# A change to a kernel

A Trainium2 kernel in Tile for eight cores. Each change is traced through the code before it is run; then its result is given, and at the end why.

## The inputs

From the reference program:

~~~python
D_MODEL = 1024
BATCH = 1
SEQ = 256
DEPTH = 1
HEAD_DIM = 64
N_HEADS = D_MODEL // 128
ATTN_WIDTH = N_HEADS * HEAD_DIM
Q_BLOCK = 128
CONV_WIDTH = D_MODEL // 2
CONV_K = 31
IN_COLS = 3 * ATTN_WIDTH + N_HEADS + 2 * CONV_WIDTH + 2 * D_MODEL
N_EXPERTS = 32
TOP_K = 4
EXPERT_FF = D_MODEL
SWIGLU_LIMIT = 7.0
SWIGLU_ALPHA = 1.702
GROUP_BLOCK = 128
PLE_DIM = 256
RMS_EPS = 1e-6
LN_EPS = 1e-5
NEG_INF = -1e30
kernel_name = "gated_fox_conformer_moe_block"
_drawn_inputs = setup_float32
def setup_float32(seed: int = 0) -> dict:
    key = jax.random.key(0)
    ks = jax.random.split(key, 32)
    L, D, E, F = DEPTH, D_MODEL, N_EXPERTS, EXPERT_FF
    f32 = jnp.float32
    def nrm(k, shape, fan_in):
        return jax.random.normal(k, shape, f32) * (fan_in ** -0.5)
    def gain(k, shape):
        return 1.0 + 0.05 * jax.random.normal(k, shape, f32)
    def small(k, shape):
        return 0.02 * jax.random.normal(k, shape, f32)
    return {
        "x": jax.random.normal(ks[0], (BATCH, SEQ, D), f32),
        "p": jax.random.normal(ks[1], (DEPTH, BATCH, SEQ, PLE_DIM), f32),
        "norm_mix": gain(ks[2], (L, D)),
        "w_in": nrm(ks[3], (L, D, IN_COLS), D),
        "b_forget": jax.random.uniform(ks[4], (L, N_HEADS), f32, 1.0, 6.0),
        "w_attn_out": nrm(ks[5], (L, ATTN_WIDTH, D), ATTN_WIDTH),
        "conv_w": nrm(ks[6], (L, CONV_K, CONV_WIDTH), CONV_K),
        "conv_b": small(ks[7], (L, CONV_WIDTH)),
        "conv_ln_g": gain(ks[8], (L, CONV_WIDTH)),
        "conv_ln_b": small(ks[9], (L, CONV_WIDTH)),
        "w_conv_out": nrm(ks[10], (L, CONV_WIDTH, D), CONV_WIDTH),
        "w_o": nrm(ks[11], (L, D, D), D),
        "norm_ffn": gain(ks[12], (L, D)),
        "w_router": nrm(ks[13], (L, D, E), D),
        "b_router": 0.01 * jax.random.normal(ks[14], (L, E), f32),
        "w_gate": nrm(ks[15], (L, E, D, F), D),
        "b_gate": small(ks[16], (L, E, F)),
        "w_up": nrm(ks[17], (L, E, D, F), D),
        "b_up": small(ks[18], (L, E, F)),
        "w_down": nrm(ks[19], (L, E, F, D), F),
        "b_down": small(ks[20], (L, E, D)),
        "norm_ple": gain(ks[21], (L, D)),
        "w_ple_gate": nrm(ks[22], (L, D, D), D),
        "w_ple_proj": nrm(ks[23], (L, PLE_DIM, D), PLE_DIM),
        "norm_final": gain(ks[24], (D,)),
    }
def setup_float32(seed=0):
    import zlib
    import numpy as np
    out = dict(_drawn_inputs(seed))
    spreads = {}
    factors = {'b_gate': 7.093, 'b_up': 8.0, 'b_down': 6.724, 'norm_ple': 6.775}
    for name, (base, spread) in spreads.items():
        noise = np.random.default_rng([zlib.crc32(name.encode()), seed]).standard_normal(out[name].shape)
        drawn = base * np.exp(spread * noise) if base else spread * noise
        out[name] = __import__('jax').numpy.asarray(drawn.astype(out[name].dtype))
    for name, factor in factors.items():
        out[name] = (out[name] * factor).astype(out[name].dtype)
    return out
def setup_inputs():
    return {k: jnp.asarray(v).astype(jnp.bfloat16) for k, v in setup_float32(0).items()}
~~~

## The kernel

This version passes the check below.

~~~python
from concourse import mybir
import concourse.bass as bass
_A = ("core_a", "core_b", "hbm")
BF = mybir.dt.bfloat16
HF = mybir.dt.float16
F32 = mybir.dt.float32
I32 = mybir.dt.int32
ALU = mybir.AluOpType
ACTF = mybir.ActivationFunctionType
AX = mybir.AxisListType
OVER = 64
C = 64
def input_shard_spec():
    return {
        "p": (None, None, _A, None),
        "w_attn_out": (None, None, _A),
        "conv_w": (None, None, _A),
        "conv_b": (None, _A),
        "conv_ln_g": (None, _A),
        "conv_ln_b": (None, _A),
        "w_conv_out": (None, None, _A),
        "w_o": (None, None, _A),
        "w_router": (None, _A, None),
        "w_gate": (None, _A, None, None),
        "b_gate": (None, _A, None),
        "w_up": (None, _A, None, None),
        "b_up": (None, _A, None),
        "w_down": (None, _A, None, None),
    }
def _rsqrt(nc, pool, x, shape, name, steps=2):
    v = nc.vector
    y = pool.tile(shape, F32, name=name + "_y")
    a = pool.tile(shape, F32, name=name + "_a")
    xh = pool.tile(shape, F32, name=name + "_h")
    v.tensor_scalar(out=y[:].bitcast(I32), in0=x.bitcast(I32), scalar1=-0.5, scalar2=float(0x5F3759DF), op0=ALU.mult, op1=ALU.add)
    v.tensor_scalar(out=xh[:], in0=x, scalar1=-0.5, scalar2=None, op0=ALU.mult)
    narrow = shape[1] <= 2
    for _ in range(steps):
        if narrow:
            for c in range(shape[1]):
                s = slice(c, c + 1)
                v.scalar_tensor_tensor(out=a[:, s], in0=y[:, s], scalar=xh[:, s], in1=y[:, s], op0=ALU.mult, op1=ALU.mult)
        else:
            v.tensor_tensor(out=a[:], in0=y[:], in1=y[:], op=ALU.mult)
            v.tensor_tensor(out=a[:], in0=a[:], in1=xh[:], op=ALU.mult)
        v.scalar_tensor_tensor(out=y[:], in0=a[:], scalar=1.5, in1=y[:], op0=ALU.add, op1=ALU.mult)
    return y
def _rsqrt_act(nc, y, x, bias, scale=1.0):
    nc.scalar.activation(out=y, in_=x, func=ACTF.Ln, scale=scale, bias=bias)
    nc.scalar.activation(out=y, in_=y, func=ACTF.Exp, scale=-0.5)
def kernel(tc, ins, outs):
    nc = tc.nc
    with tc.sbuf_pool(name="sb", bufs=1) as sb, tc.psum_pool(name="ps", bufs=1) as ps:
        _body(tc, nc, ins, outs, sb, ps)
def _body(tc, nc, ins, outs, sb, ps):
    v, act, pe, gp, sp = nc.vector, nc.scalar, nc.tensor, nc.gpsimd, nc.sync
    pid_sp = sp.partition_id()
    pid_v = v.partition_id()
    def T(shape, dt, name, **kw):
        return sb.tile(shape, dt, name=name, **kw)
    def bank(name, dt=F32, tag="mx"):
        return ps.tile([128, 512 if dt == F32 else 1024], dt, name=name, tag=tag, bufs=4 if tag == "mx" else 2)
    NB = 29
    def chunk(dt, name):
        return sb.tile([128, 8, 256], dt, name=name, tag="wch", bufs=NB)
    def scr(name, n=256):
        return sb.tile([128, n], F32, name=name, tag="scr", bufs=4)
    order = tc.manual_schedule(engines={v.engine, act.engine, pe.engine, gp.engine})
    order.__enter__()
    act.preload_act_table_set("natural_log_exp_and_others")
    X = ins["x"][0]
    W = ins["w_in"][0]
    wv_ = W.rearrange("(k p) c -> p k c", p=128)
    x_sb = chunk(BF, "x_sb")[:].rearrange("p a b -> p (a b)").rearrange("p (t d) -> p t d", t=2)
    rowa = T([8, 128], BF, "rowa")
    rowb = T([64, 128], BF, "rowb")
    rowc = T([32, 128], BF, "rowc")
    v.memset(rowb[:], 0.0)
    v.memset(rowc[:], 0.0)
    win1 = chunk(BF, "win1")
    win2 = chunk(BF, "win2")
    win3 = T([128, 8, 66], BF, "win3")
    bfg_b = T([128, 1], BF, "bfg_b")
    wmx = chunk(BF, "wmx")
    wac, wo = wmx[:, :, 0:128], wmx[:, :, 128:256]
    xc = T([128, 2, 128], BF, "xc")
    xv = X.rearrange("(s t b) d -> t s b d", s=8, t=2)
    wr = T([128, 32], BF, "wr")
    brb = T([128, 32], BF, "brb")
    ball = T([128, 128], BF, "ball")
    v.memset(ball[:], 0.0)
    bdn = T([32, 1024], BF, "bdn")
    pown = T([32, 256], BF, "pown")
    def dma(out, in_):
        return sp.dma_start(out=out, in_=in_)
    def wload(w_, dst, src, n):
        dma(w_[:, :, dst:dst + n], wv_[:, :, bass.ds(pid_sp * n + src, n)])
    dma(x_sb[:, 0, :], X[0:128, :])
    dma(rowa[:], ins["norm_mix"][0].rearrange("(k p) -> k p", p=128))
    dma(x_sb[:, 1, :], X[128:256, :])
    wload(win3, 64, 1536, 1)
    dma(bfg_b[:], ins["b_forget"][0, bass.ds(pid_sp, 1)].unsqueeze(0).broadcast_to([128, 1]))
    wload(win1, 192, 2056, 64)
    wload(win1, 128, 512, 64)
    dma(rowb[32:63, 0:64], ins["conv_w"][0])
    wload(win1, 64, 1544, 64)
    dma(rowb[25:26, 64:128], ins["conv_b"][0:1, :])
    wload(win1, 0, 0, 64)
    dma(rowb[26:27, 64:128], ins["conv_ln_g"][0:1, :])
    wload(win3, 0, 1024, 64)
    dma(rowb[27:28, 64:128], ins["conv_ln_b"][0:1, :])
    wload(win2, 0, 2568, 128)
    dma(rowc[24:25, :], ins["norm_ffn"][0:1, bass.ds(pid_sp * 128, 128)])
    wload(win2, 128, 3592, 128)
    dma(wr[:], ins["w_router"][0])
    dma(wac[0:64], ins["w_attn_out"][0].rearrange("(r d) c -> d r c", d=64))
    dma(brb[:], ins["b_router"][0:1, :].broadcast_to([128, 32]))
    dma(wac[64:128], ins["w_conv_out"][0].rearrange("(r d) c -> d r c", d=64))
    for t in range(2):
        dma(xc[:, t, :], xv[t, :, :, bass.ds(pid_sp * 128, 128)])
    dma(rowc[0:8, :], ins["norm_ffn"][0].rearrange("(k p) -> k p", p=128))
    dma(rowc[8:16, :], ins["norm_ple"][0].rearrange("(k p) -> k p", p=128))
    dma(rowc[16:24, :], ins["norm_final"].rearrange("(k p) -> k p", p=128))
    dma(wo, ins["w_o"][0].rearrange("(r d) c -> d r c", d=128))
    late = [
        (ball[0:32, :], ins["b_gate"][0].rearrange("e (k f) -> (e k) f", f=128)),
        (ball[32:64, :], ins["b_up"][0].rearrange("e (k f) -> (e k) f", f=128)),
        (bdn[:], ins["b_down"][0]),
        (pown[:], ins["p"][0, 0]),
    ]
    chunks = {}
    loads = []
    depth = [4]
    def pace(i):
        d = depth[0]
        if len(loads) >= d:
            tc.add_manual_dep(i.ins, loads[-d].ins.name, mybir.DependencyInfo(mybir.DependencyClass.Sync, mybir.DependencyReason.DATA), reason="pace")
        loads.append(i)
    def load_w(key, src):
        w = chunk(BF, "wch")
        sv = src.rearrange("(k p) c -> p k c", p=128)
        for q in range(2):
            pace(dma(w[:, q * 4:q * 4 + 4], sv[:, q * 4:q * 4 + 4]))
            if late:
                dma(*late.pop(0))
        chunks[key] = w
    def load_expert(e, n, cs):
        for c in cs:
            for m in n:
                load_w((m, e, c), ins[m][0, e, :, c * 256:(c + 1) * 256])
    id32 = T([128, 128], F32, "id32")
    gp.memset(id32[:], 1.0)
    gp.affine_select(out=id32[:], in_=id32[:], compare_op=ALU.is_equal, fill=0.0, base=0, pattern=[[-1, 128]], channel_multiplier=1)
    idb = T([128, 128], BF, "idb")
    gp.tensor_copy(idb[:], id32[:])
    idh = T([128, 128], HF, "idh")
    gp.tensor_copy(idh[:], id32[:])
    triw = T([128, 256], HF, "triw")
    gp.memset(triw[:], 1.0)
    gp.affine_select(out=triw[:, 0:128], in_=triw[:, 0:128], compare_op=ALU.is_ge, fill=0.0, base=0, pattern=[[1, 128]], channel_multiplier=-1)
    maskb = T([128, 128], BF, "maskb")
    gp.memset(maskb[:], 0.0)
    gp.affine_select(out=maskb[:], in_=maskb[:], compare_op=ALU.is_ge, fill=-1e30, base=0, pattern=[[-1, 128]], channel_multiplier=1)
    onesh = T([128, 128], HF, "onesh")
    v.memset(onesh[:], 1.0)
    onesb = T([128, 128], BF, "onesb")
    v.memset(onesb[:], 1.0)
    z2 = T([128, 288], HF, "z2")
    v.memset(z2[:], 0.0)
    eps = T([128, 1], F32, "eps")
    v.memset(eps[:], 1e-6)
    iota2 = T([128, 2, C], F32, "iota2")
    gp.iota(iota2[:], pattern=[[0, 2], [1, C]], base=1, channel_multiplier=0, allow_small_or_imprecise_dtypes=True)
    tril = T([128, 128], HF, "tril")
    gp.memset(tril[:], 1.0)
    gp.affine_select(out=tril[:], in_=tril[:], compare_op=ALU.is_gt, fill=0.0, base=0, pattern=[[1, 128]], channel_multiplier=-1)
    sel = T([128, 2, 32], HF, "sel")
    own = T([128, 2, 32], HF, "own")
    gp.memset(sel[:], 0.0)
    gp.memset(own[:], 0.0)
    l_ = T([128, 2, 40], F32, "l_")
    l2 = T([128, 2, 40], F32, "l2")
    gp.memset(l_[:], -3.0e38)
    top = T([128, 2, 8], F32, "top")
    t4 = T([128, 2, 8], F32, "t4")
    gp.memset(t4[:], -3.0e38)
    zb = T([128, 512], BF, "zb")
    v.memset(zb[:], 0.0)
    def warm(n):
        wb = bank("warm", tag="m")
        for _ in range(n):
            pe.matmul(wb[:], lhsT=onesb[:], rhs=zb[:], start=True, stop=True)
    id2 = T([128, 64], HF, "id2")
    v.tensor_tensor(out=id2[:], in0=id32[:, 0:64], in1=id32[:, 64:128], op=ALU.add)
    mine0 = T([128, 4], F32, "mine0")
    ev0 = T([128, 8, 4], F32, "ev0")
    mine1 = T([128, 256], HF, "mine1")
    ev1 = T([128, 8, 256], HF, "ev1")
    mine2 = T([128, 256], HF, "mine2")
    ev2 = T([128, 8, 256], HF, "ev2")
    mine3 = T([128, 2, 128], HF, "mine3")
    ev3 = T([128, 8, 2, 128], HF, "ev3")
    mine4 = T([128, 66], F32, "mine4")
    ev4 = T([128, 8, 66], F32, "ev4")
    ysend = T([128, 2, 1024], HF, "ysend")
    parts = ((0, 512), (512, 256), (768, 256))
    yrecv = [T([128, 2, n], HF, f"yrecv{i}") for i, (_, n) in enumerate(parts)]
    fin = T([128, 256], BF, "fin")
    finr = T([128, 8, 256], BF, "finr")
    recvs = [ev0[:], ev1[:], ev2[:], ev3[:], ev4[:], *[y[:] for y in yrecv], finr[:]]
    with tc.collective(replica_groups=[list(range(8))], shared_outs=recvs, sems=len(recvs) + 1) as cc:
        nsem = [0]
        def exch(out, in_, **kw):
            s = cc.sems[nsem[0]]
            nsem[0] += 1
            inc = cc.remote_dma_broadcast_einops(out, in_, remote_sem=s, **kw)
            cc.wait_inc(s, inc, acquire=[out])
            return cc.last_trigger
        warm(11)
        xn = chunk(HF, "xn")[:].rearrange("p a b -> p (a b)").rearrange("p (t d) -> p t d", t=2)
        ssx = T([128, 2, 2], F32, "ssx")
        for t in range(2):
            act.activation(out=xn[:, t, 0:512], in_=x_sb[:, t, 0:512], func=ACTF.Square, scale=1.0 / 32, accum_out=ssx[:, t, 0:1])
            v.tensor_tensor_reduce(out=xn[:, t, 512:1024], in0=x_sb[:, t, 512:1024], in1=x_sb[:, t, 512:1024], scale=1.0 / 1024, scalar=1e-6, op0=ALU.mult, op1=ALU.add, accum_out=ssx[:, t, 1:2])
        rx = T([128, 2], F32, "rx")
        for t in range(2):
            act.activation(out=rx[:, t:t + 1], in_=ssx[:, t, 0:1], func=ACTF.Ln, bias=ssx[:, t, 1:2])
        act.activation(out=rx[:], in_=rx[:], func=ACTF.Exp, scale=-0.5)
        b_ga = bank("b_ga", BF, tag="gu")
        pe.transpose(b_ga[:, 0:8], rowa[:], idb[0:8, 0:8])
        gmix = T([128, 8], F32, "gmix")
        v.tensor_copy(gmix[:], b_ga[:, 0:8])
        for h in range(2):
            for t in range(2):
                c = slice(h * 512, h * 512 + 512)
                v.tensor_scalar(out=xn[:, t, c], in0=x_sb[:, t, c], scalar1=rx[:, t:t + 1], scalar2=None, op0=ALU.mult)
        xnT = chunk(HF, "xnT")
        for k in range(8):
            b = bank("xtp", HF, tag="gu" if k % 2 else "m")
            for t in range(2):
                pe.transpose(b[:, t * 128:(t + 1) * 128], xn[:, t, k * 128:(k + 1) * 128], idh[:])
            if k % 2:
                act.activation(out=xnT[:, k, :], in_=b[:, 0:256], func=ACTF.Copy, scale=gmix[:, k:k + 1])
            else:
                v.tensor_scalar(out=xnT[:, k, :], in0=b[:, 0:256], scalar1=gmix[:, k:k + 1], scalar2=None, op0=ALU.mult)
        b_gb = bank("b_gb", BF, tag="m")
        pe.transpose(b_gb[:, 0:64], rowb[:], idb[0:64, 0:64])
        vec = T([128, 32], F32, "vec")
        v.tensor_copy(vec[:], b_gb[:, 0:32])
        hi = slice(64, 128)
        cbias = vec[hi, 25:26]
        ch = T([128, 2], F32, "ch")
        v.tensor_scalar(out=ch[hi], in0=vec[hi, 26:28], scalar1=0.5, scalar2=None, op0=ALU.mult)
        wT2 = T([128, 16], HF, "wT2")
        for s in range(2):
            v.tensor_scalar(out=wT2[s * 64:(s + 1) * 64, :], in0=b_gb[0:64, 32:64].rearrange("p (j s) -> p s j", s=2)[:, s, :], scalar1=0.5, scalar2=None, op0=ALU.mult)
        dg = T([128, 16, 64], HF, "dg")
        gp.tensor_tensor(out=dg[:], in0=id2[:].unsqueeze(1).broadcast_to([128, 16, 64]), in1=wT2[:].unsqueeze(2).broadcast_to([128, 16, 64]), op=ALU.mult)
        b_v = bank("b_v")
        b_kg = bank("b_kg")
        b_qa = bank("b_qa")
        b_g = bank("b_g")
        for t in range(2):
            for k in range(8):
                pe.matmul(b_v[:, 128 + t:129 + t], lhsT=xnT[:, k, t * 128:(t + 1) * 128], rhs=win3[:, k, 64:65], start=k == 0, stop=k == 7)
        for k in range(8):
            pe.matmul(b_kg[:, 0:256], lhsT=win1[:, k, 128:256], rhs=xnT[:, k, :], start=k == 0, stop=k == 7)
        for k in range(8):
            pe.matmul(b_qa[:, 0:256], lhsT=win1[:, k, 0:128], rhs=xnT[:, k, :], start=k == 0, stop=k == 7)
        bfg = T([128, 1], F32, "bfg")
        v.tensor_copy(bfg[:], bfg_b[:])
        fa = T([128, 2], F32, "fa")
        act.activation(out=fa[:], in_=b_v[:, 128:130], func=ACTF.Abs, bias=bfg[:])
        act.activation(out=fa[:], in_=fa[:], func=ACTF.Exp, scale=-1.0)
        act.activation(out=fa[:], in_=fa[:], func=ACTF.Ln, bias=1.0)
        nfl = T([128, 2], F32, "nfl")
        v.tensor_scalar(out=nfl[:], in0=b_v[:, 128:130], scalar1=-1.0, scalar2=bfg[:], op0=ALU.mult, op1=ALU.subtract)
        nlf = T([128, 2], F32, "nlf")
        v.scalar_tensor_tensor(out=nlf[:], in0=nfl[:], scalar=0.0, in1=fa[:], op0=ALU.max, op1=ALU.add)
        nl = T([128, 2, 2], HF, "nl")
        v.tensor_copy(nl[:, 0, :], nlf[:])
        v.tensor_tensor(out=nl[:, 1, :], in0=nlf[:], in1=nl[:, 0, :], op=ALU.subtract)
        tg = scr("tg")
        act.activation(out=tg[hi, :], in_=b_kg[hi, 0:256], func=ACTF.Tanh, scale=0.5)
        v.scalar_tensor_tensor(out=z2[hi, 29:285], in0=tg[hi, :], scalar=1.0, in1=b_qa[hi, 0:256], op0=ALU.add, op1=ALU.mult)
        v.tensor_copy(z2[0:64, 30:286], z2[hi, 29:285])
        qT = T([64, 256], HF, "qT")
        kT = T([64, 256], HF, "kT")
        act.activation(out=qT[:], in_=b_qa[0:64, 0:256], func=ACTF.Copy, scale=0.125)
        act.activation(out=kT[:], in_=b_kg[0:64, 0:256], func=ACTF.Copy)
        b_c = bank("b_c", tag="gu")
        for j in range(16):
            pe.matmul(b_c[hi, 0:256], lhsT=dg[:, j, :], rhs=z2[:, 2 * j:2 * j + 256], start=j == 0, stop=j == 15)
        zc = scr("zc")
        zs = T([128, 2, 256], HF, "zs")
        sqc = T([128, 256], BF, "sqc")
        act.activation(out=zc[hi], in_=b_c[hi, 0:256], func=ACTF.Identity, bias=cbias)
        act.activation(out=sqc[hi], in_=b_c[hi, 0:256], func=ACTF.Square, bias=cbias)
        v.tensor_scalar(out=zs[hi, 0, :], in0=b_c[hi, 0:256], scalar1=cbias, scalar2=None, op0=ALU.add)
        b_s = bank("b_s", tag="m")
        for t in range(2):
            pe.matmul(b_s[:, t:t + 1], lhsT=zs[hi, 0, t * 128:(t + 1) * 128], rhs=onesh[hi, 0:1], start=True, stop=True)
            pe.matmul(b_s[:, 2 + t:3 + t], lhsT=sqc[hi, t * 128:(t + 1) * 128], rhs=onesb[hi, 0:1], start=True, stop=True)
        v.tensor_copy(mine0[:], b_s[:, 0:4])
        exch(ev0[:], mine0[:], repeat="R p f -> S p R f")
        for t in range(2):
            for k in range(8):
                pe.matmul(b_v[:, t * 64:t * 64 + 64], lhsT=xnT[:, k, t * 128:(t + 1) * 128], rhs=win3[:, k, 0:64], start=k == 0, stop=k == 7)
        vt = T([128, 2, 64], HF, "vt")
        pt = T([128, 3, 128], HF, "pt")
        b_pt = bank("b_pt", HF, tag="m")
        sc = {}
        for i in (1, 0):
            n = 128 * (i + 1)
            s_ = sc[i] = bank(f"b_s{i}", tag="gu")
            pe.matmul(s_[:, 0:n], lhsT=qT[:, i * 128:(i + 1) * 128], rhs=kT[:, 0:n], start=True, stop=False, skip_group_check=True)
            for q in range(2):
                pe.matmul(s_[:, 0:n], lhsT=nl[:, q, 0:1].broadcast_to([128, 128]), rhs=triw[:, 0:n], start=False, stop=False, skip_group_check=True)
            if i:
                for q in range(2):
                    pe.matmul(s_[:, 128:256], lhsT=nl[:, q, 1:2].broadcast_to([128, 128]), rhs=triw[:, 0:128], start=False, stop=False, skip_group_check=True)
            pe.matmul(s_[:, n - 128:n], lhsT=idh[:], rhs=maskb[:], start=False, stop=True, skip_group_check=True)
        nm, pr, rs, rr, ph = {}, {}, {}, {}, {}
        for i in (1, 0):
            nm[i] = T([128, 1], F32, f"nm{i}")
            pr[i] = scr(f"pr{i}")
            rs[i] = T([128, 1], F32, f"rs{i}")
            rr[i] = T([128, 1], F32, f"rr{i}")
            ph[i] = T([128, 256], HF, f"ph{i}")
        def row_max(i):
            n = 128 * (i + 1)
            v.tensor_reduce(out=nm[i][:], in_=sc[i][:, 0:n], axis=AX.X, op=ALU.max, negate=True)
            act.activation(out=pr[i][:, 0:n], in_=sc[i][:, 0:n], func=ACTF.Exp, bias=nm[i][:], accum_out=rs[i][:])
        def scale_rows(i):
            n = 128 * (i + 1)
            v.tensor_scalar(out=ph[i][:, 0:n], in0=pr[i][:, 0:n], scalar1=rr[i][:], scalar2=None, op0=ALU.mult)
            for kt in range(i + 1):
                j = i + kt
                pe.transpose(b_pt[:, j * 128:(j + 1) * 128], ph[i][:, kt * 128:(kt + 1) * 128], idh[:])
        st = T([128, 4], F32, "st")
        mu = T([128, 2], F32, "mu")
        var = T([128, 2], F32, "var")
        zc2 = scr("zc2")
        v.tensor_copy(vt[:].rearrange("p t c -> p (t c)"), b_v[:, 0:128])
        row_max(1)
        v.tensor_reduce(out=st[:], in_=ev0[:].rearrange("p r c -> p c r"), axis=AX.X, op=ALU.add)
        row_max(0)
        v.scalar_tensor_tensor(out=var[:], in0=st[:, 0:2], scalar=1.0 / (512 * 512), in1=st[:, 0:2], op0=ALU.mult, op1=ALU.mult)
        v.reciprocal(rr[1][:], rs[1][:])
        v.scalar_tensor_tensor(out=var[:], in0=st[:, 2:4], scalar=1.0 / 512, in1=var[:], op0=ALU.mult, op1=ALU.subtract)
        scale_rows(1)
        v.tensor_scalar(out=var[:], in0=var[:], scalar1=0.0, scalar2=1e-5, op0=ALU.max, op1=ALU.add)
        v.reciprocal(rr[0][:], rs[0][:])
        v.tensor_scalar(out=mu[:], in0=st[:, 0:2], scalar1=1.0 / 512, scalar2=None, op0=ALU.mult)
        scale_rows(0)
        rl = _rsqrt(nc, sb, var[:], [128, 2], "rl")
        v.tensor_copy(pt[:].rearrange("p a b -> p (a b)"), b_pt[:, 0:384])
        b_o = bank("b_o", tag="m")
        pe.matmul(b_o[0:64, 0:128], lhsT=vt[:, 0, :], rhs=pt[:, 0, :], start=True, stop=True)
        pe.matmul(b_o[0:64, 128:256], lhsT=vt[:, 0, :], rhs=pt[:, 1, :], start=True, stop=False)
        pe.matmul(b_o[0:64, 128:256], lhsT=vt[:, 1, :], rhs=pt[:, 2, :], start=False, stop=True)
        act.activation(out=mine1[0:64, :], in_=b_o[0:64, 0:256], func=ACTF.Copy)
        exch(ev1[0:64], mine1[0:64], repeat="R p f -> S p R f")
        rs4 = T([128, 2, 2], F32, "rs4")
        v.tensor_copy(rs4[:, :, 0], rl[:])
        v.scalar_tensor_tensor(out=rs4[:, :, 1], in0=mu[:], scalar=-1.0, in1=rl[:], op0=ALU.mult, op1=ALU.mult)
        rsp = T([128, 2, 4], BF, "rsp")
        v.tensor_copy(rsp[:, 0, :], rs4[:].rearrange("p t q -> p (t q)"))
        v.tensor_tensor(out=rsp[:, 1, :], in0=rs4[:].rearrange("p t q -> p (t q)"), in1=rsp[:, 0, :], op=ALU.subtract)
        v.tensor_scalar(out=zc2[hi], in0=zc[hi], scalar1=ch[hi, 0:1], scalar2=None, op0=ALU.mult)
        b_l = bank("b_l", tag="gu")
        for tq in range(4):
            for q in range(2):
                pe.matmul(b_l[:, tq * 128:(tq + 1) * 128], lhsT=rsp[:, q, tq:tq + 1].broadcast_to([128, 128]), rhs=idb[:], start=q == 0, stop=q == 1)
        blv = b_l[:].rearrange("p (t q c) -> p t q c", t=2, q=2)
        def halves(a):
            return a.rearrange("p (t c) -> p t c", t=2)
        sh2 = scr("sh2")
        act.activation(out=halves(sh2[hi]), in_=blv[hi, :, 1, :], func=ACTF.Identity, scale=ch[hi, 0:1], bias=ch[hi, 1:2])
        v.tensor_tensor(out=halves(zc2[hi]), in0=blv[hi, :, 0, :], in1=halves(zc2[hi]), op=ALU.mult)
        v.tensor_tensor(out=zc2[hi], in0=zc2[hi], in1=sh2[hi], op=ALU.add)
        act.activation(out=sh2[hi], in_=zc2[hi], func=ACTF.Tanh)
        v.scalar_tensor_tensor(out=mine1[hi], in0=sh2[hi], scalar=1.0, in1=zc2[hi], op0=ALU.add, op1=ALU.mult)
        exch(ev1[hi], mine1[hi], repeat="R p f -> S p R f")
        for j in range(2):
            for k in range(8):
                pe.matmul(b_g[:, j * 256:(j + 1) * 256], lhsT=win2[:, k, j * 128:(j + 1) * 128], rhs=xnT[:, k, :], start=k == 0, stop=k == 7)
        sg = T([128, 512], F32, "sg")
        act.activation(out=sg[:], in_=b_g[:], func=ACTF.Tanh, scale=0.5)
        b_xt = bank("b_xt", BF, tag="m")
        for t in range(2):
            pe.transpose(b_xt[:, t * 128:(t + 1) * 128], xc[:, t, :], idb[:])
        xcT = scr("xcT")
        act.activation(out=xcT[:], in_=b_xt[:, 0:256], func=ACTF.Copy)
        b_gc = bank("b_gc", BF, tag="m")
        pe.transpose(b_gc[:, 0:32], rowc[:], idb[0:32, 0:32])
        vec2 = T([128, 32], F32, "vec2")
        act.activation(out=vec2[:], in_=b_gc[:, 0:32], func=ACTF.Copy)
        gffn, gple, gfin, gown = vec2[:, 0:8], vec2[:, 8:16], vec2[:, 16:24], vec2[:, 24:25]
        wrg = T([128, 32], HF, "wrg")
        v.tensor_scalar(out=wrg[:], in0=wr[:], scalar1=gown, scalar2=None, op0=ALU.mult)
        m32 = T([128, 32], F32, "m32")
        v.tensor_reduce(out=m32[:], in_=id32[:].rearrange("p (r b) -> p b r", r=4), axis=AX.X, op=ALU.add)
        s32 = T([128, 16], F32, "s32")
        v.tensor_reduce(out=s32[:], in_=id32[:].rearrange("p (r b) -> p b r", r=8), axis=AX.X, op=ALU.add)
        for t in range(2):
            v.tensor_copy(sel[:, t, t * 16:(t + 1) * 16], s32[:])
            v.tensor_copy(own[:, t, t * 16:(t + 1) * 16], id32[:, bass.ds(pid_v * 16, 16)])
        act.preload_act_table_set("natural_log_exp_and_others")
        b_a = bank("b_a")
        b_cc = bank("b_cc")
        for r in range(8):
            pe.matmul(b_a[:, 0:256], lhsT=wac[0:64, r, :], rhs=ev1[0:64, r, :], start=r == 0, stop=r == 7)
        warm(4)
        for r in range(8):
            pe.matmul(b_cc[:, 0:256], lhsT=wac[64:128, r, :], rhs=ev1[64:128, r, :], start=r == 0, stop=r == 7)
        ma = scr("ma")
        mc = scr("mc")
        v.scalar_tensor_tensor(out=ma[:], in0=sg[:, 0:256], scalar=1.0, in1=b_a[:, 0:256], op0=ALU.add, op1=ALU.mult)
        v.scalar_tensor_tensor(out=mc[:], in0=sg[:, 256:512], scalar=1.0, in1=b_cc[:, 0:256], op0=ALU.add, op1=ALU.mult)
        v.tensor_tensor(
            out=mine2[:].rearrange("p (t s b) -> p s t b", s=8, t=2),
            in0=ma[:].rearrange("p (s t b) -> p s t b", s=8, t=2),
            in1=mc[:].rearrange("p (s t b) -> p s t b", s=8, t=2),
            op=ALU.add,
        )
        exch(ev2[:], mine2[:], repeat="R p f -> S p R f")
        warm(12)
        b_ht = bank("b_ht")
        for r in range(8):
            pe.matmul(b_ht[:, 0:256], lhsT=wo[:, r, :], rhs=ev2[:, r, :], start=r == 0, stop=r == 7)
        b_h = bank("b_h")
        for t in range(2):
            for r in range(8):
                pe.matmul(b_h[:, t * 128:(t + 1) * 128], lhsT=ev2[:, r, t * 128:(t + 1) * 128], rhs=wo[:, r, :], start=r == 0, stop=r == 7)
        hcT = T([128, 256], HF, "hcT")
        v.scalar_tensor_tensor(out=hcT[:], in0=b_ht[:, 0:256], scalar=0.5, in1=xcT[:], op0=ALU.mult, op1=ALU.add)
        sqh = T([128, 256], BF, "sqh")
        act.activation(out=sqh[:], in_=hcT[:], func=ACTF.Square)
        b_r = bank("b_r", tag="m")
        for t in range(2):
            pe.matmul(b_r[:, 2 + t * 32:34 + t * 32], lhsT=hcT[:, t * 128:(t + 1) * 128], rhs=wrg[:], start=True, stop=True)
            pe.matmul(b_r[:, t:t + 1], lhsT=sqh[:, t * 128:(t + 1) * 128], rhs=onesb[:, 0:1], start=True, stop=True)
        v.tensor_copy(mine4[:], b_r[:, 0:66])
        exch(ev4[:], mine4[:], repeat="R p f -> S p R f")
        v.scalar_tensor_tensor(out=mine3[:], in0=b_h[:, 0:256].rearrange("p (t c) -> p t c", t=2), scalar=0.5, in1=xc[:], op0=ALU.mult, op1=ALU.add)
        exch(ev3[:], mine3[:], repeat="R p t f -> S p R t f")
        lg = T([128, 66], F32, "lg")
        v.tensor_reduce(out=lg[:, 0:2], in_=ev4[:, :, 0:2].rearrange("p r c -> p c r"), axis=AX.X, op=ALU.add)
        rh = T([128, 2], F32, "rh")
        _rsqrt_act(nc, rh[:], lg[:, 0:2], eps[:], 1.0 / 1024)
        v.tensor_reduce(out=lg[:, 2:66], in_=ev4[:, :, 2:66].rearrange("p r c -> p c r"), axis=AX.X, op=ALU.add)
        hs = T([128, 8, 2, 128], HF, "hs")
        for t in range(2):
            v.scalar_tensor_tensor(out=l_[:, t, 0:32], in0=lg[:, 2 + t * 32:34 + t * 32], scalar=rh[:, t:t + 1], in1=brb[:], op0=ALU.mult, op1=ALU.add)
        for t in range(2):
            v.max(top[:, t, :], l_[:, t, 0:32])
        v.tensor_copy(t4[:, :, 0:4], top[:, :, 0:4])
        for t in range(2):
            v.match_replace(l2[:, t, :], t4[:, t, :], l_[:, t, :], -2.0e38)
        mloc = T([128, 2, 4], HF, "mloc")
        v.tensor_tensor(out=mloc[:], in0=l2[:, :, bass.ds(pid_v * 4, 4)], in1=l_[:, :, bass.ds(pid_v * 4, 4)], op=ALU.not_equal)
        warm(12)
        b_p = bank("b_p", tag="gu")
        pe.matmul(b_p[:, 0:4], lhsT=tril[:], rhs=mloc[:, 0, :], start=True, stop=True)
        pe.matmul(b_p[:, 4:8], lhsT=onesh[:], rhs=mloc[:, 0, :], start=True, stop=False)
        pe.matmul(b_p[:, 4:8], lhsT=tril[:], rhs=mloc[:, 1, :], start=False, stop=True)
        act.activation(out=hs[:, :, 0, :], in_=ev3[:, :, 0, :], func=ACTF.Copy, scale=rh[:, 0:1])
        pos = T([128, 2, 4], F32, "pos")
        v.scalar_tensor_tensor(out=pos[:].rearrange("p t e -> p (t e)"), in0=b_p[:, 0:8], scalar=1.0, in1=mloc[:].rearrange("p t e -> p (t e)"), op0=ALU.add, op1=ALU.mult)
        pg = T([128, 2, 4, C], HF, "pg")
        for t in range(2):
            v.tensor_tensor(
                out=pg[:, t], in0=iota2[:, 0, :].unsqueeze(1).broadcast_to([128, 4, C]),
                in1=pos[:, t, :].unsqueeze(2).broadcast_to([128, 4, C]), op=ALU.is_equal,
            )
        v.tensor_scalar(out=hs[:, :, 1, :], in0=ev3[:, :, 1, :], scalar1=rh[:, 1:2], scalar2=None, op0=ALU.mult)
        xg = T([128, 8, 4 * C], HF, "xg")
        for k in range(8):
            b = bank("b_xg")
            for t in range(2):
                pe.matmul(b[:, 0:256], lhsT=hs[:, k, t, :], rhs=pg[:, t].rearrange("p e c -> p (e c)"), start=t == 0, stop=t == 1)
            if k % 2:
                act.activation(out=xg[:, k, :], in_=b[:, 0:256], func=ACTF.Copy, scale=gffn[:, k:k + 1])
            else:
                v.tensor_scalar(out=xg[:, k, :], in0=b[:, 0:256], scalar1=gffn[:, k:k + 1], scalar2=None, op0=ALU.mult)
        pgT = T([128, 4, 2, 128], HF, "pgT")
        def make_pgt(e):
            b = bank("b_pgt", HF, tag="m")
            for t in range(2):
                pw = T([128, 2, C], HF, "pw", tag="pw", bufs=2)
                v.tensor_scalar(out=pw[:], in0=iota2[:], scalar1=pos[:, t, e:e + 1], scalar2=gloc[:, t, e:e + 1], op0=ALU.is_equal, op1=ALU.mult)
                pe.transpose(b[:, t * 128:(t + 1) * 128], pw[:].rearrange("p a c -> p (a c)"), idh[:])
            act.activation(out=pgT[:, e].rearrange("p t c -> p (t c)"), in_=b[:, 0:256], func=ACTF.Copy)
        def load_all(es):
            for e in es:
                if e == 2:
                    depth[0] = 6
                load_expert(e, ("w_gate", "w_up"), range(4))
                load_expert(e, ("w_down",), range(2 if e == 3 else 4))
        load_all((0, 1, 2))
        def load_ple(c):
            load_w(("ple", 0, c), ins["w_ple_gate"][0, :, c * 256:(c + 1) * 256])
        def load_rest():
            load_all((3,))
            depth[0] = 4
            wpp = chunk(BF, "wpp")[:].rearrange("p a b -> p (a b)").rearrange("p (t d) -> p t d", t=2)
            load_expert(3, ("w_down",), range(2, 4))
            pace(dma(wpp, ins["w_ple_proj"][0].rearrange("(k p) c -> p k c", p=128)))
            depth[0] = 3
            for c in range(3):
                load_ple(c)
            return wpp
        over_loads = []
        def behind(i):
            for o in over_loads:
                if o.ins.engine == i.ins.engine:
                    tc.add_manual_dep(i.ins, o.ins.name, mybir.DependencyInfo(mybir.DependencyClass.NoSync, mybir.DependencyReason.SCHED_ONLY), reason="flag first")
        def gate_up(e, hf):
            gu = ps.tile([128, 4, 2, C], F32, name="gu", tag="gu", bufs=2)
            for f in range(4):
                ft = hf * 4 + f
                cch, co = ft // 2, (ft % 2) * 128
                for q, n in enumerate(("w_gate", "w_up")):
                    r = q * 32 + e * 8 + ft
                    i = pe.matmul(gu[:, f, q, :], lhsT=ball[:], rhs=idh[:, r:r + 1].broadcast_to([128, C]), start=True, stop=False)
                    if f == q == 0:
                        behind(i)
                    for k in range(8):
                        pe.matmul(gu[:, f, q, :], lhsT=chunks[n, e, cch][:, k, co:co + 128], rhs=xg[:, k, e * C:(e + 1) * C], start=False, stop=k == 7)
            g1 = T([128, 4, C], F32, "g1", tag="g1", bufs=2)
            t1 = T([128, 4, C], F32, "t1", tag="t1", bufs=2)
            u1 = T([128, 4, C], F32, "u1", tag="u1", bufs=2)
            ht = T([128, 4, C], HF, "ht", tag="ht", bufs=4)
            fl = lambda a: a[:].rearrange("p a b -> p (a b)")
            behind(v.tensor_scalar(out=g1[:], in0=gu[:, :, 0, :], scalar1=7.0, scalar2=None, op0=ALU.min))
            behind(act.activation(out=t1[:], in_=g1[:], func=ACTF.Tanh, scale=0.851))
            v.tensor_scalar(out=u1[:], in0=gu[:, :, 1, :], scalar1=7.0, scalar2=-7.0, op0=ALU.min, op1=ALU.max)
            v.scalar_tensor_tensor(out=fl(u1), in0=fl(u1), scalar=1.0, in1=fl(g1), op0=ALU.add, op1=ALU.mult)
            v.scalar_tensor_tensor(out=fl(ht), in0=fl(t1), scalar=1.0, in1=fl(u1), op0=ALU.add, op1=ALU.mult)
            return ht
        ybk = {}
        def down(e, c, hts):
            b = bank("ye", tag="m")
            for f in range(4):
                for hf in range(2):
                    pe.matmul(b[hf * 64:(hf + 1) * 64, 0:256], lhsT=hts[hf][:, f, :], rhs=chunks["w_down", e, c][:, hf * 4 + f, :], start=f == 0, stop=f == 3)
            ye = T([128, 256], HF, "ye16", tag="ye16", bufs=3)
            act.activation(out=ye[:], in_=b[:, 0:256], func=ACTF.Copy)
            return ye
        def scatter(e, c, ye):
            for t in range(2):
                if (t, c // 2) not in ybk:
                    ybk[t, c // 2] = bank(f"y{t}{c // 2}")
                pe.matmul(ybk[t, c // 2][:, (c % 2) * 256:(c % 2 + 1) * 256], lhsT=pgT[:, e, t, :], rhs=ye[:], start=e == 0 and c % 2 == 0, stop=e == 3, skip_group_check=True)
        def overflow_pass():
            gfb = T([128, 2, 4], F32, "gfb")
            v.scalar_tensor_tensor(out=gfb[:], in0=pos[:], scalar=C + 0.5, in1=gloc[:], op0=ALU.is_gt, op1=ALU.mult)
            wbuf, xT, hT, yacc = finr, ev1, ev2, ysend
            v.memset(yacc[:], 0.0)
            b = bank("b_bT", tag="gu")
            pe.matmul(b[:, 0:64], lhsT=ball[:], rhs=idb[:, 0:64], start=True, stop=True)
            bT = T([128, 64], F32, "bT")
            v.tensor_copy(bT[:], b[:, 0:64])
            for k in range(8):
                b = bank("b_xT", HF, tag="m")
                for t in range(2):
                    pe.transpose(b[:, t * 128:(t + 1) * 128], hs[:, k, t, :], idh[:])
                v.tensor_scalar(out=xT[:, k, :], in0=b[:, 0:256], scalar1=gffn[:, k:k + 1], scalar2=None, op0=ALU.mult)
            def fetch(n, e, c):
                src = ins[n][0, bass.ds(e, 1), :, bass.ds(c * 256, 256)]
                act.dma_start(out=wbuf[:], in_=src.rearrange("o (k p) c -> p (o k) c", p=128))
            with tc.For_i(0, 4) as e:
                with tc.For_i(0, 4) as c:
                    gub = []
                    for n in ("w_gate", "w_up"):
                        fetch(n, e, c)
                        b = bank("b_gu", tag="gu")
                        for f in range(2):
                            for k in range(8):
                                pe.matmul(b[:, f * 256:(f + 1) * 256], lhsT=wbuf[:, k, f * 128:(f + 1) * 128], rhs=xT[:, k, :], start=k == 0, stop=k == 7)
                        gub.append(b)
                    for f in range(2):
                        cs = slice(f * 256, (f + 1) * 256)
                        g1 = T([128, 256], F32, "og1", tag="g1", bufs=2)
                        t1 = T([128, 256], F32, "ot1", tag="t1", bufs=2)
                        u1 = T([128, 256], F32, "ou1", tag="u1", bufs=2)
                        r = e * 8 + c * 2 + f
                        v.tensor_scalar(out=g1[:], in0=gub[0][:, cs], scalar1=bT[:, bass.ds(r, 1)], scalar2=7.0, op0=ALU.add, op1=ALU.min)
                        act.activation(out=t1[:], in_=g1[:], func=ACTF.Tanh, scale=0.851)
                        v.tensor_scalar(out=u1[:], in0=gub[1][:, cs], scalar1=bT[:, bass.ds(r + 32, 1)], scalar2=7.0, op0=ALU.add, op1=ALU.min)
                        v.tensor_scalar(out=u1[:], in0=u1[:], scalar1=-7.0, scalar2=1.0, op0=ALU.max, op1=ALU.add)
                        v.tensor_tensor(out=u1[:], in0=u1[:], in1=g1[:], op=ALU.mult)
                        v.scalar_tensor_tensor(out=hT[:, bass.ds(c * 2 + f, 1), :].rearrange("p o t -> p (o t)"), in0=t1[:], scalar=1.0, in1=u1[:], op0=ALU.add, op1=ALU.mult)
                with tc.For_i(0, 4) as c:
                    fetch("w_down", e, c)
                    for t in range(2):
                        b = bank("b_dn", tag="m")
                        for k in range(8):
                            pe.matmul(b[:, 0:256], lhsT=hT[:, k, t * 128:(t + 1) * 128], rhs=wbuf[:, k, :], start=k == 0, stop=k == 7)
                        ya = yacc[:, t, bass.ds(c * 256, 256)]
                        v.scalar_tensor_tensor(out=ya, in0=b[:, 0:256], scalar=gfb[:, t, bass.ds(e, 1)], in1=ya, op0=ALU.mult, op1=ALU.add)
            for t in range(2):
                for q in range(2):
                    pe.matmul(ybk[t, q][:], lhsT=idh[:], rhs=yacc[:, t, q * 512:(q + 1) * 512], start=False, stop=False, skip_group_check=True)
        def send(i):
            c0, n = parts[i]
            for t in range(2):
                o, src = ysend[:, t, c0:c0 + n], ybk[t, c0 // 512][:, c0 % 512:c0 % 512 + n]
                if t:
                    act.activation(out=o, in_=src, func=ACTF.Copy)
                else:
                    v.tensor_copy(o, src)
            return exch(yrecv[i][:], ysend[:, :, c0:c0 + n], rearrange="R (S b) t f -> S (R b) t f")
        def owner_terms():
            pownh = T([32, 256], HF, "pownh")
            gp.tensor_copy(pownh[:], pown[:])
            gh = T([128, 2, 32], HF, "gh")
            gp.tensor_copy(gh[:], gate[:])
            b_gt = bank("b_gt", tag="m")
            for t in range(2):
                pe.matmul(b_gt[0:32, 0:32], lhsT=gh[:, t, :], rhs=own[:, t, :], start=t == 0, stop=t == 1)
            gT = T([32, 32], HF, "gT")
            v.tensor_copy(gT[:], b_gt[0:32, 0:32])
            b_re = bank("b_re", tag="m")
            for k in range(8):
                for t in range(2):
                    pe.matmul(b_re[:, k * 32:(k + 1) * 32], lhsT=ev3[:, k, t, :], rhs=own[:, t, :], start=k == 0 and t == 0, stop=False, skip_group_check=True)
            for k in range(8):
                pe.matmul(b_re[:, k * 32:(k + 1) * 32], lhsT=bdn[:, k * 128:(k + 1) * 128], rhs=gT[:], start=False, stop=k == 7, skip_group_check=True)
            res = T([128, 256], HF, "res")
            act.activation(out=res[:], in_=b_re[:, 0:256], func=ACTF.Copy)
            b_pT = bank("b_pT", HF, tag="m")
            for k in range(2):
                pe.transpose(b_pT[:, k * 32:(k + 1) * 32], pownh[:, k * 128:(k + 1) * 128], idh[0:32, 0:32])
            pT = T([128, 2, 32], HF, "pT")
            v.tensor_copy(pT[:].rearrange("p a b -> p (a b)"), b_pT[:, 0:64])
            return res, pT
        for e in range(4):
            hts = [gate_up(e, 0)]
            if e == 0:
                nm8 = T([128, 2], F32, "nm8")
                v.tensor_scalar(out=nm8[:], in0=top[:, :, 0], scalar1=-1.0, scalar2=None, op0=ALU.mult)
                ex = T([128, 2, 32], F32, "ex")
                ex4 = T([128, 2, 4], F32, "ex4")
                den = T([128, 2], F32, "den")
                for t in range(2):
                    act.activation(out=ex4[:, t, :], in_=t4[:, t, 0:4], func=ACTF.Exp, bias=nm8[:, t:t + 1], accum_out=den[:, t:t + 1])
                    act.activation(out=ex[:, t, :], in_=l_[:, t, 0:32], func=ACTF.Exp, bias=nm8[:, t:t + 1])
                v.reciprocal(den[:], den[:])
                mask = T([128, 2, 32], F32, "mask")
                v.tensor_tensor(out=mask[:], in0=l2[:, :, 0:32], in1=l_[:, :, 0:32], op=ALU.not_equal)
                gate = T([128, 2, 32], F32, "gate")
                for t in range(2):
                    v.scalar_tensor_tensor(out=gate[:, t, :], in0=ex[:, t, :], scalar=den[:, t:t + 1], in1=mask[:, t, :], op0=ALU.mult, op1=ALU.mult)
                b_n = bank("b_n", tag="m")
                for t in range(2):
                    pe.matmul(b_n[:, 0:4], lhsT=onesh[:], rhs=mloc[:, t, :], start=t == 0, stop=t == 1)
                nmax = T([128, 1], F32, "nmax")
                v.tensor_reduce(out=nmax[:], in_=b_n[:, 0:4], axis=AX.X, op=ALU.max)
                ovf = T([128, 1], I32, "ovf")
                v.tensor_scalar(out=ovf[:], in0=nmax[:], scalar1=OVER + 0.5, scalar2=None, op0=ALU.is_gt)
                gloc = T([128, 2, 4], F32, "gloc")
                v.tensor_scalar(out=gloc[:], in0=gate[:, :, bass.ds(pid_v * 4, 4)], scalar1=0.5, scalar2=None, op0=ALU.mult)
            make_pgt(e)
            if e == 1:
                over_loads, (over,) = nc.values_load_multi_w_load_instructions(ovf[0:1, 0:1], min_val=0, max_val=1)
                tc.mark_branch_hint_location("over")
            hts.append(gate_up(e, 1))
            if e == 0:
                order.__exit__(None, None, None)
            if e < 3:
                yes = [down(e, 0, hts)]
                for c in range(4):
                    if c < 3:
                        yes.append(down(e, c + 1, hts))
                    scatter(e, c, yes[c])
            if e == 1:
                res, pT = owner_terms()
            if e == 2:
                with tc.If(over != 0, preferred_fallthrough_block=True, label="over"):
                    overflow_pass()
                wpp = load_rest()
        order = tc.manual_schedule(engines={v.engine, act.engine, pe.engine, gp.engine})
        order.__enter__()
        warm(3)
        for c in range(4):
            y = down(3, c, hts)
            warm(1)
            scatter(3, c, y)
            if c == 1:
                yT = ps.tile([128, 8, 32], F32, name="yT", tag="gu", bufs=2)
                pe.matmul(yT[:].rearrange("p k j -> p (k j)"), lhsT=idh[:], rhs=res[:], start=True, stop=False, skip_group_check=True)
            if c < 3:
                warm(1)
            if c:
                last = send(c - 1)
        act.preload_act_table_set("natural_log_exp_and_others")
        w = chunk(BF, "wch")
        chunks["ple", 0, 3] = w
        for q in range(2):
            i = dma(w[:, q * 4:q * 4 + 4], ins["w_ple_gate"][0, q * 512:q * 512 + 512, 768:1024].rearrange("(k p) c -> p k c", p=128))
            tc.add_manual_dep(i.ins, last.ins.name, mybir.DependencyInfo(mybir.DependencyClass.Sync, mybir.DependencyReason.DATA), reason="pace")
        b_pp = bank("b_pp", tag="m")
        for m in range(8):
            for k in range(2):
                pe.matmul(b_pp[:, m * 32:(m + 1) * 32], lhsT=wpp[:, k, m * 128:(m + 1) * 128], rhs=pT[:, k, :], start=k == 0, stop=k == 1)
        pp = T([128, 256], F32, "pp")
        act.activation(out=pp[:], in_=b_pp[:, 0:256], func=ACTF.Copy, scale=0.5)
        hpp = scr("hpp")
        sq = T([128, 8, 32], BF, "sq")
        hg = T([128, 8, 32], HF, "hg")
        b_ss = bank("b_ss")
        b_pg = bank("b_pg")
        def ple(m, ks):
            for k in ks:
                pe.matmul(b_pg[:, m * 32:(m + 1) * 32], lhsT=chunks["ple", 0, m // 2][:, k, (m % 2) * 128:(m % 2 + 1) * 128], rhs=hg[:, k, :], start=k == 0 and m == 0, stop=k == 7, skip_group_check=True)
        for i, (c0, n) in enumerate(parts):
            k0, k1 = c0 // 128, (c0 + n) // 128
            for k in range(k0, k1):
                for t in range(2):
                    pe.matmul(yT[:, k, :], lhsT=yrecv[i][:, t, (k - k0) * 128:(k - k0 + 1) * 128], rhs=sel[:, t, :], start=False, stop=t == 1, skip_group_check=True)
            act.activation(out=sq[:, k0:k1], in_=yT[:, k0:k1, :], func=ACTF.Square)
            v.tensor_tensor(out=hg[:, k0:k1], in0=yT[:, k0:k1, :], in1=gple[:, k0:k1].unsqueeze(2).broadcast_to([128, k1 - k0, 32]), op=ALU.mult)
            for k in range(k0, k1):
                pe.matmul(b_ss[:, 0:32], lhsT=onesb[:], rhs=sq[:, k, :], start=k == 0, stop=k == 7)
            for m in range(2):
                ple(m, range(k0, k1))
        rp = T([128, 32], F32, "rp")
        _rsqrt_act(nc, rp[:], b_ss[:, 0:32], eps[:], 1.0 / 1024)
        act.preload_act_table_set("exp_and_others")
        v.tensor_tensor(out=hpp[:], in0=yT[:].rearrange("p k j -> p (k j)"), in1=pp[:], op=ALU.add)
        ar = scr("ar")
        h3 = scr("h3")
        sq3 = T([128, 8, 32], BF, "sq3")
        hf16 = T([128, 8, 32], HF, "hf16")
        b_s3 = bank("b_s3")
        b_f = bank("b_f", HF, tag="gu")
        def piece(m0, m1, final):
            c, n = slice(m0 * 32, m1 * 32), m1 - m0
            three = lambda a: a.rearrange("p (m j) -> p m j", m=n)
            v.tensor_tensor(out=three(ar[:, c]), in0=three(b_pg[:, c]), in1=rp[:].unsqueeze(1).broadcast_to([128, n, 32]), op=ALU.mult)
            act.activation(out=ar[:, c], in_=ar[:, c], func=ACTF.Tanh, scale=0.5)
            if final:
                act.preload_act_table_set("natural_log_exp_and_others")
            v.tensor_tensor(out=h3[:, c], in0=ar[:, c], in1=pp[:, c], op=ALU.mult)
            v.tensor_tensor(out=h3[:, c], in0=h3[:, c], in1=hpp[:, c], op=ALU.add)
            if final:
                v.tensor_tensor(out=sq3[:, m0:m1], in0=three(h3[:, c]), in1=three(h3[:, c]), op=ALU.mult)
            else:
                act.activation(out=sq3[:, m0:m1], in_=three(h3[:, c]), func=ACTF.Square)
            v.tensor_tensor(out=hf16[:, m0:m1], in0=three(h3[:, c]), in1=gfin[:, m0:m1].unsqueeze(2).broadcast_to([128, n, 32]), op=ALU.mult)
        def piece_pe(m0, m1):
            for k in range(m0, m1):
                pe.matmul(b_s3[:, 0:32], lhsT=onesb[:], rhs=sq3[:, k, :], start=k == 0, stop=k == 7)
            for k in range(m0, m1):
                pe.transpose(b_f[(k // 2) * 32:(k // 2 + 1) * 32, (k % 2) * 128:(k % 2 + 1) * 128], hf16[:, k, :], idh[:])
        for m in range(2, 6):
            ple(m, range(8))
        piece(0, 6, False)
        for ks in (range(4), range(4, 8)):
            for m in range(6, 8):
                ple(m, ks)
        piece(6, 8, True)
        piece_pe(0, 6)
        piece_pe(6, 8)
        s3 = T([128, 1], F32, "s3")
        s3j = T([128, 32], F32, "s3j")
        v.tensor_tensor_reduce(out=s3j[:], in0=b_s3[:, 0:32], in1=m32[:], scale=1.0 / 1024, scalar=0.0, op0=ALU.mult, op1=ALU.add, accum_out=s3[:])
        r3 = T([128, 1], F32, "r3")
        _rsqrt_act(nc, r3[:], s3[:], eps[:])
        v.tensor_scalar(out=fin[:], in0=b_f[:, 0:256], scalar1=r3[:], scalar2=None, op0=ALU.mult)
        exch(finr[:], fin[:], repeat="R p f -> S p R f")
        order.__exit__(None, None, None)
    ov = outs[0][0].rearrange("(r j) (q c) -> q j r c", j=32, q=4)
    for q in range(4):
        (sp, act)[q % 2].dma_start(out=ov[q], in_=finr[q * 32:(q + 1) * 32])
~~~

## The check

Each version is built for the chip and then run in the instruction-level simulator with its race detector on. The run must end, and the outputs must be finite and agree with the reference within bounds. A version can fail by a data race, a semaphore race, a deadlock, NaN or inf, wrong values, a read of memory that it has not written, or a refusal by the build. The simulator fills memory that was never written with NaN and refuses most reads of bytes that still belong to an earlier tile. Tile gives a tile its slot at its first write; tiles of one tag take their slots in the order in which the code first writes them, while other ready work may be reordered; a deadlock over slots is found when the kernel is built.

## Change 1, to the kernel above

~~~diff
--- before.py
+++ after.py
@@ -82,7 +82,7 @@
     win3 = T([128, 8, 66], BF, "win3")
     bfg_b = T([128, 1], BF, "bfg_b")
     wmx = chunk(BF, "wmx")
-    wac, wo = wmx[:, :, 0:128], wmx[:, :, 128:256]
+    wac, wo = (wmx[:].rearrange("p a b -> p (a b)").rearrange("p (h j c) -> p h j c", h=2, j=8)[:, h] for h in range(2))
     xc = T([128, 2, 128], BF, "xc")
     xv = X.rearrange("(s t b) d -> t s b d", s=8, t=2)
     wr = T([128, 32], BF, "wr")
@@ -98,9 +98,11 @@
     dma(x_sb[:, 0, :], X[0:128, :])
     dma(rowa[:], ins["norm_mix"][0].rearrange("(k p) -> k p", p=128))
     dma(x_sb[:, 1, :], X[128:256, :])
+    dma(wac[0:64], ins["w_attn_out"][0].rearrange("(p j) c -> p j c", j=8))
+    dma(wac[64:128], ins["w_conv_out"][0].rearrange("(p j) c -> p j c", j=8))
     wload(win3, 64, 1536, 1)
+    wload(win1, 192, 2056, 64)
     dma(bfg_b[:], ins["b_forget"][0, bass.ds(pid_sp, 1)].unsqueeze(0).broadcast_to([128, 1]))
-    wload(win1, 192, 2056, 64)
     wload(win1, 128, 512, 64)
     dma(rowb[32:63, 0:64], ins["conv_w"][0])
     wload(win1, 64, 1544, 64)
@@ -112,17 +114,15 @@
     wload(win2, 0, 2568, 128)
     dma(rowc[24:25, :], ins["norm_ffn"][0:1, bass.ds(pid_sp * 128, 128)])
     wload(win2, 128, 3592, 128)
-    dma(wr[:], ins["w_router"][0])
-    dma(wac[0:64], ins["w_attn_out"][0].rearrange("(r d) c -> d r c", d=64))
-    dma(brb[:], ins["b_router"][0:1, :].broadcast_to([128, 32]))
-    dma(wac[64:128], ins["w_conv_out"][0].rearrange("(r d) c -> d r c", d=64))
-    for t in range(2):
-        dma(xc[:, t, :], xv[t, :, :, bass.ds(pid_sp * 128, 128)])
-    dma(rowc[0:8, :], ins["norm_ffn"][0].rearrange("(k p) -> k p", p=128))
-    dma(rowc[8:16, :], ins["norm_ple"][0].rearrange("(k p) -> k p", p=128))
-    dma(rowc[16:24, :], ins["norm_final"].rearrange("(k p) -> k p", p=128))
-    dma(wo, ins["w_o"][0].rearrange("(r d) c -> d r c", d=128))
+    dma(wo, ins["w_o"][0].rearrange("(p j) c -> p j c", j=8))
     late = [
+        (xc[:, 0, :], xv[0, :, :, bass.ds(pid_sp * 128, 128)]),
+        (xc[:, 1, :], xv[1, :, :, bass.ds(pid_sp * 128, 128)]),
+        (rowc[0:8, :], ins["norm_ffn"][0].rearrange("(k p) -> k p", p=128)),
+        (rowc[8:16, :], ins["norm_ple"][0].rearrange("(k p) -> k p", p=128)),
+        (rowc[16:24, :], ins["norm_final"].rearrange("(k p) -> k p", p=128)),
+        (wr[:], ins["w_router"][0]),
+        (brb[:], ins["b_router"][0:1, :].broadcast_to([128, 32])),
         (ball[0:32, :], ins["b_gate"][0].rearrange("e (k f) -> (e k) f", f=128)),
         (ball[32:64, :], ins["b_up"][0].rearrange("e (k f) -> (e k) f", f=128)),
         (bdn[:], ins["b_down"][0]),
@@ -360,7 +360,7 @@
         pe.matmul(b_o[0:64, 128:256], lhsT=vt[:, 0, :], rhs=pt[:, 1, :], start=True, stop=False)
         pe.matmul(b_o[0:64, 128:256], lhsT=vt[:, 1, :], rhs=pt[:, 2, :], start=False, stop=True)
         act.activation(out=mine1[0:64, :], in_=b_o[0:64, 0:256], func=ACTF.Copy)
-        exch(ev1[0:64], mine1[0:64], repeat="R p f -> S p R f")
+        exch(ev1[0:64], mine1[0:64], repeat="R (p j) f -> S (R p) j f", sizes={"j": 8})
         rs4 = T([128, 2, 2], F32, "rs4")
         v.tensor_copy(rs4[:, :, 0], rl[:])
         v.scalar_tensor_tensor(out=rs4[:, :, 1], in0=mu[:], scalar=-1.0, in1=rl[:], op0=ALU.mult, op1=ALU.mult)
@@ -381,7 +381,7 @@
         v.tensor_tensor(out=zc2[hi], in0=zc2[hi], in1=sh2[hi], op=ALU.add)
         act.activation(out=sh2[hi], in_=zc2[hi], func=ACTF.Tanh)
         v.scalar_tensor_tensor(out=mine1[hi], in0=sh2[hi], scalar=1.0, in1=zc2[hi], op0=ALU.add, op1=ALU.mult)
-        exch(ev1[hi], mine1[hi], repeat="R p f -> S p R f")
+        exch(ev1[hi], mine1[hi], repeat="R (p j) f -> S (R p) j f", sizes={"j": 8})
         for j in range(2):
             for k in range(8):
                 pe.matmul(b_g[:, j * 256:(j + 1) * 256], lhsT=win2[:, k, j * 128:(j + 1) * 128], rhs=xnT[:, k, :], start=k == 0, stop=k == 7)
@@ -424,7 +424,7 @@
             in1=mc[:].rearrange("p (s t b) -> p s t b", s=8, t=2),
             op=ALU.add,
         )
-        exch(ev2[:], mine2[:], repeat="R p f -> S p R f")
+        exch(ev2[:], mine2[:], repeat="R (p j) f -> S (R p) j f", sizes={"j": 8})
         warm(12)
         b_ht = bank("b_ht")
         for r in range(8):
~~~

### Trace

1. Hunks in the diff's order.
- `wac, wo`: two views of `wmx`, now halves of the flattened 2048 columns instead of column slices of each 256-wide row.
- Load list, first part: the two `wac` loads move to before `wload(win3, 64, 1536, 1)` and use `"(p j) c -> p j c"`. One `win1` load swaps places with `bfg_b`.
- Load list, second part: `wr`, `brb`, both `xc` loads and `rowc[0:24]` leave the immediate list and become the first seven entries of `late`. `wo` gets the `(p j)` layout.
- The two `ev1` exchanges and the `ev2` exchange use `"R (p j) f -> S (R p) j f"` with `sizes={"j": 8}`.
- Pool tags, PSUM banks and the semaphore count stay: nine receives, `sems=len(recvs) + 1`.

2. Views of `wmx`. `chunk` gives `[128, 8, 256]`, which is 2048 elements a partition. `"p (h j c) -> p h j c"` with h=2, j=8 gives c=128. `[:, 0]` is columns 0..1023 and `[:, 1]` is columns 1024..2047, each `[128, 8, 128]`. They are disjoint and together fill the chunk. The generator yields exactly two values for two names. The later uses `wac[0:64, r, :]`, `wac[64:128, r, :]` and `wo[:, r, :]` index three dimensions, so the shapes hold. The tag `wch` still has one first write for `wmx`, now ahead of the `win1` and `win2` first writes; 29 slots leave room for these early chunks.

3. Do weight rows still meet the right activation rows? For attention, `w_attn_out` has 512 rows and a 128-column shard. Partition p, index j holds row 8p+j. Core R owns rows 64R+d, with d = 8p'+j, so the row is 8(8R+p')+j. The exchange puts it at partition `(R p)` = 8R+p', index j.
- First trip: R=0, d=0 goes to partition 0, j=0, row 0.
- Middle: R=3, d=29 gives p'=3, j=5, partition 27; the weight row is 221 = 192+29.
- Last: R=7, d=63 gives partition 63, j=7, row 511.
The convolution half is the same on partitions 64..127. For `wo`, core R owns rows 128R+d, d = 8p'+j with p' up to 15, at partition 16R+p'; the last is partition 127, j=7, row 1023. The loops over `r` now run over j, and all eight terms are still summed. The algebra agrees for `b_a`, `b_cc`, `b_ht` and `b_h`.

4. Is the new exchange legal as an access pattern? The source `mine1[0:64]` is split into `(p j)`, so j steps whole partitions in a non-leading dimension if the helper emits one pattern. The Trainium skill's page on DMA warns that such an SBUF-side pattern builds and mis-addresses, because the partition comes from dim 0 alone. The body of `remote_dma_broadcast_einops` is not printed, and neither is its handling of `sizes`. Whether it splits the copy into several transfers cannot be read here, so this stays a risk rather than a finding.

5. Who writes the moved operands, and when in the code? `late` is only a Python list of pairs; no DMA is issued when it is built. Its sole consumer is in `load_w`: `if late: dma(*late.pop(0))`, once per q. `load_w` is reached only through `load_expert` and `load_ple`. Those are called only from `load_all` and `load_rest`, and the first call is `load_all((0, 1, 2))`, which stands after the `xg` loop and after `def make_pgt`.

Running it by hand: the first `load_w`, key (`w_gate`, 0, 0), pops `xc[:, 0, :]` at q=0 and `xc[:, 1, :]` at q=1. The second pops `rowc[0:8]` and `rowc[8:16]`, the third `rowc[16:24]` and `wr`, the fourth `brb` and the `b_gate` half of `ball`. The sixth pops `pown`, the eleventh entry. All eleven are issued well within the expert loads, but all after that call.

6. Which reads stand before that call?
- `pe.transpose(b_xt[:, t * 128:(t + 1) * 128], xc[:, t, :], idb[:])`, just after `sg`. `xc` is made by `T([128, 2, 128], BF, "xc")` and has no memset. The original loop that filled it is removed.
- `pe.transpose(b_gc[:, 0:32], rowc[:], idb[0:32, 0:32])`. `rowc` has `v.memset(rowc[:], 0.0)` and row 24, so it is written, but rows 0..23 are zeros here. `gffn`, `gple` and `gfin` would all be zero.
- `v.tensor_scalar(out=wrg[:], in0=wr[:], ...)`. `wr` has no memset.
- `v.scalar_tensor_tensor(out=mine3[:], ..., in1=xc[:], ...)` reads `xc` again.
- `v.scalar_tensor_tensor(out=l_[:, t, 0:32], ..., in1=brb[:], ...)`. `brb` has no memset.

7. Could the scheduler pull the DMAs ahead of these reads? `sp` is outside `manual_schedule`, so SP work may be placed freely where it is ready. Dependencies, however, come from the access history in traced order. At the trace of the `b_xt` transpose no write to `xc` exists, so no read-after-write edge is made. The later DMA into `xc` sees an earlier read and is ordered after it as write-after-read. That closes the escape: the tracked order fixes read first, load second.

8. How does the old `late` content differ? `ball` is cleared by `v.memset(ball[:], 0.0)` and first read in `gate_up`, which is called after `load_all`. `bdn` and `pown` are first read in `owner_terms`, called at `e == 1`. Those four follow their loads in code order. The seven new entries do not.

9. Remaining places. The `bfg_b` swap touches separate buffers: `bfg_b` is read at `v.tensor_copy(bfg[:], bfg_b[:])`, after both loads in code. `wac` is written before `b_a`, and `wo` before `b_ht`. `pace` counts only `loads` entries, and `late` DMAs are not entered in it, so the pacing edges are unchanged.

10. Weighing. The einops source pattern is a possible fault, but its deciding lines are not printed. The moved loads are a certain fault on every schedule: `xc`, `wr` and `brb` are read with no earlier write, and the reads cannot be reordered behind the loads. The first in code is the `xc` transpose into `b_xt`. Zero gains from `rowc` would give wrong values later, and the NaN fill would spread from `xc`, but both lie behind the unwritten read itself. The forecast is a read of memory that was never written, met at `xc`.

Verdict before the run: it reads memory that it has not written, or goes out of bounds (chance of passing: 3 in 100).

### Result

The version produced NaN or inf.

~~~text
concourse.bass_interp.WorkerFailure: Worker process crashed during simulation: 1 (exit code 1), 2 (exit code 1), 3 (exit code 1), 4 (exit code 1), 5 (exit code 1), 6 (exit code 1), 7 (exit code 1), 8 (exit code 1)
Worker 1 raised bass_rust.NonfiniteError: b_xt_491 has 32768 nan elements, 100%
(The other workers' errors are in this exception's `raised`, and on stderr.)
~~~

## Trying a fix

Steps 5 to 7 found this fault: `xc` is transposed into `b_xt` before `late` loads it. The 32768 NaN elements are 128 partitions times the 256 columns that the `xcT` activation reads. `rowc[0:24]`, `wr` and `brb` share the slip; all need loads before their reads.

~~~diff
--- before.py
+++ after.py
@@ -116,12 +116,12 @@
     wload(win2, 128, 3592, 128)
     dma(wo, ins["w_o"][0].rearrange("(p j) c -> p j c", j=8))
+    for t in range(2):
+        dma(xc[:, t, :], xv[t, :, :, bass.ds(pid_sp * 128, 128)])
+    dma(rowc[0:8, :], ins["norm_ffn"][0].rearrange("(k p) -> k p", p=128))
+    dma(rowc[8:16, :], ins["norm_ple"][0].rearrange("(k p) -> k p", p=128))
+    dma(rowc[16:24, :], ins["norm_final"].rearrange("(k p) -> k p", p=128))
+    dma(wr[:], ins["w_router"][0])
+    dma(brb[:], ins["b_router"][0:1, :].broadcast_to([128, 32]))
     late = [
-        (xc[:, 0, :], xv[0, :, :, bass.ds(pid_sp * 128, 128)]),
-        (xc[:, 1, :], xv[1, :, :, bass.ds(pid_sp * 128, 128)]),
-        (rowc[0:8, :], ins["norm_ffn"][0].rearrange("(k p) -> k p", p=128)),
-        (rowc[8:16, :], ins["norm_ple"][0].rearrange("(k p) -> k p", p=128)),
-        (rowc[16:24, :], ins["norm_final"].rearrange("(k p) -> k p", p=128)),
-        (wr[:], ins["w_router"][0]),
-        (brb[:], ins["b_router"][0:1, :].broadcast_to([128, 32])),
         (ball[0:32, :], ins["b_gate"][0].rearrange("e (k f) -> (e k) f", f=128)),
         (ball[32:64, :], ins["b_up"][0].rearrange("e (k f) -> (e k) f", f=128)),
~~~

The seven loads are now traced before every read of `xc`, `rowc`, `wr` and `brb`, so each read waits for its data. They use existing tiles and add no slot or semaphore of the collective; `late` again holds four pairs, all popped before their readers. The remaining risk is the `(p j)` exchange pattern, whose values the first fault may have hidden. The build accepted it and its row arithmetic agrees, so a pass is likely. Chance of passing: 87 in 100.

The patched version passed the check.

The run confirms that loading `xc`, `rowc[0:24]`, `wr` and `brb` ahead of their readers cures the fault; the patched version was not run on a chip. The new `wmx` halves, the `(p j)` loads and the three exchanges passed with it, but none was tested alone. The patch gives up the deferral of the seven loads into `late`. The code would also let `wr` and `brb` load later, just ahead of `wrg` and `l_`.

## Why change 1 failed

The rule that decides the case comes from the dependency tracking over the traced code: a tile's load must be traced before its reader, because a DMA traced later is only ordered after the read. Before the change the immediate load list protected these lines, since it stood ahead of all of them.

On a chip the code shows harm: `xc`, `wr` and `brb` would hold leftover bytes, and the zeroed `rowc` makes `gffn`, `gple` and `gfin` zero (not run).

The trace in hindsight. Steps 5 to 7 decided it, and they hold. Step 10 forecast "a read of memory that was never written"; the cause is that, but the checker reported it as NaN in `b_xt`. Step 4 left the partition-stepping source of `remote_dma_broadcast_einops` open because its body is not printed; the patched version keeps those three exchanges, so the simulator accepts them, which settles nothing for a chip. The new `wmx` layout of steps 2 and 3 is also kept there. The `rowc`, `wr` and `brb` faults of step 6 are absent from the patched version, as their loads stand in the immediate list again.

To carry over. When loads move into a list that is drained as a side effect of other calls, find the first call that drains it, count its pops, and check that each moved tile's load is traced before its first reader.
